# A change to a kernel

A Trainium2 kernel in raw Bass. Each change is traced through the code before it is run; then its result is given, and at the end why.

## The inputs

From the reference program:

~~~python
D_MODEL = 1024
BATCH = 1
SEQ = 1024
DEPTH = 1
MIX_WIDTH = D_MODEL
SB_HEADS = 8
SB_HEAD_DIM = 64
SB_WIDTH = SB_HEADS * SB_HEAD_DIM
SB_SCALE = SB_HEAD_DIM ** -0.5
MLA_HEADS = 4
QK_NOPE = 128
QK_ROPE = 64
V_DIM = 128
Q_LORA = 256
KV_LORA = 128
MLA_WIDTH = MLA_HEADS * V_DIM
MLA_SCALE = (QK_NOPE + QK_ROPE) ** -0.5
ROPE_BASE = 10000.0
IN_COLS = 3 * SB_WIDTH + Q_LORA + KV_LORA + QK_ROPE
D_FF = 4 * D_MODEL
BLOCK_Q = 128
NORM_EPS = 1e-6
_first_inputs = first_inputs
_narrow_inputs = first_inputs
DEPTH_2 = 2
BLOCK = 128
HEAD_DIM = 64
N_HEADS_FOX = 16
N_HEADS_DIL = 16
WIDTH_FOX = N_HEADS_FOX * HEAD_DIM
WIDTH_DIL = N_HEADS_DIL * HEAD_DIM
DIL_PATTERNS = ((128, 1), (512, 4), (2048, 16))
N_HEADS_RET = 4
RET_QK_DIM = 256
RET_V_DIM = 512
RET_CHUNK = 128
ROT_BASE = 10000.0
EPS = 1e-6
NEG = -1e30
N_EVEN = (DEPTH_2 + 1) // 2
N_ODD = DEPTH_2 // 2
EVEN_IN = 4 * WIDTH_FOX + N_HEADS_FOX + 4 * WIDTH_DIL
EVEN_MIX = WIDTH_FOX + WIDTH_DIL
f32 = jnp.float32
def setup_inputs(seed=0):
    out = dict(first_inputs(seed))
    for name, value in second_inputs(seed + 1).items():
        if name != "x":
            out[name + "_2"] = value
    return out
def setup_inputs(seed=0):
    import zlib
    import numpy as np
    out = dict(_drawn_inputs(seed))
    spreads = {}
    factors = {'even_norm_2': 8.0, 'even_b_f_2': 3.947, 'odd_norm_2': 64.0, 'final_norm_2': 7.38}
    for name, (base, spread) in spreads.items():
        noise = np.random.default_rng([zlib.crc32(name.encode()), seed]).standard_normal(out[name].shape)
        drawn = base * np.exp(spread * noise) if base else spread * noise
        out[name] = __import__('jax').numpy.asarray(drawn.astype(out[name].dtype))
    for name, factor in factors.items():
        out[name] = (out[name] * factor).astype(out[name].dtype)
    return out
~~~

## The kernel

This version passes the check below. Parts that the changes do not touch are left out, as marked.

~~~python
from contextlib import ExitStack
import numpy as np
import concourse.bass as bass
from concourse import mybir
ALU = mybir.AluOpType
ACT = mybir.ActivationFunctionType
F32 = mybir.dt.float32
FR = mybir.dt.float32r
BF16 = mybir.dt.bfloat16
I32 = mybir.dt.int32
P = 128
SEQ = 1024
D = 1024
KT = D // P
TT = SEQ // P
# ... lines 16 to 30 left out
RET_HEADS, RET_QK, RET_V = 4, 256, 512
# ... lines 32 to 39 left out
        self.sem = sem
        self.base = 0
    def at(self, v):
        return v + self.base
    def close(self, counts):
        self.base += counts
def shape_tables():
# ... lines 47 to 50 left out
    times = ((dist >= 0) & (dist <= 128)) * 1 + ((dist >= 0) & (dist <= 512) & (dist % 4 == 0)) * 1 \
# ... lines 52 to 65 left out
def program(nc, x, positions, attn_norm_g, w_in, q_a_norm_g, w_q_b, kv_a_norm_g, w_kv_b, sb_out_norm_g,
# ... lines 67 to 76 left out
    ps = top.enter_context(nc.psum_tensor("ps", [P, 8, HALF], F32))
# ... lines 78 to 100 left out
    dense_out = sem("dense_out")
    added = sem("added")
# ... lines 103 to 111 left out
    scores_ready = sem("scores_ready")
# ... lines 113 to 123 left out
    soft_act = sem("soft_act")
# ... lines 125 to 163 left out
    UH = sb0("u_hi", [P, KT, SEQ], FR)
    UL = sb0("u_lo", [P, KT, SEQ], FR)
    ident = sb0("ident", [P, P])
# ... lines 167 to 179 left out
    flat = lambda g: g.rearrange("a n -> (a n)")
    one = lambda g: g.rearrange("a k n -> (a k) n")
# ... lines 182 to 184 left out
    with nc.Block() as block:
# ... lines 186 to 198 left out
        def _(pool):
            nc.gpsimd.memset(ident[:], 0.0).then_inc(step_pool.sem, 1)
# ... lines 201 to 211 left out
            nc.gpsimd.tensor_copy(ident16[:], ident[:]).then_inc(step_pool.sem, 1)
# ... lines 213 to 237 left out
    def norm_stage(stage, segments, src=None, resident=None, dest=None, in_place=False, hi=None, lo=None, save=None,
                   ahead=None, opening=True, beside=None):
# ... lines 240 to 258 left out
        with block:
# ... lines 260 to 292 left out
            def _(act):
# ... lines 294 to 302 left out
                if turning:
                    for t in range(TT):
                        for g in range(ng):
                            n = ng * t + g
                            act.wait_ge(turned.sem, turned.at(n + 1))
                            nc.scalar.activation(hi[place(t, g)], banks(n), ACT.Copy).then_inc(hi_done.sem, 1)
            @block.vector
            def _(dve):
# ... lines 311 to 341 left out
                for t in range(TT):
                    if turning:
                        for g in range(ng):
                            n = ng * t + g
                            dve.wait_ge(hi_done.sem, hi_done.at(n + 1))
                            nc.vector.tensor_tensor(lo[place(t, g)], banks(n), hi[place(t, g)].bitcast(F32),
# ... lines 348 to 351 left out
            def _(pe):
                if ahead is not None:
                    w_open_pe(pe, ahead[0], opening)
                if turning:
                    for t in range(TT):
                        pe.wait_ge(normed.sem, normed.at(t + 1))
                        for g in range(ng):
# ... lines 359 to 361 left out
                            for c, k in enumerate(groups[g]):
                                last = nc.tensor.transpose(ps[:, n % 4, c * P:c * P + P],
                                                           xn[:, t % 2, k * P:k * P + P], ident[:])
# ... lines 365 to 378 left out
            lo_done.close(ng * TT)
        if dest is not None:
            for m in h_out:
# ... lines 382 to 388 stand in the diff
        W = sum(w for _, w, _ in segments)
        NK = W // P
        GROUPS = (range(0, TT // 2), range(TT // 2, TT))
        GT_ = TT // 2
        xt = resident if src is None else sb("x", [P, TT, W])
        NG = NK + len(more) * KT
        gain_rows = sb("gain_rows", [NG, P])
        gains = gain_cols if more else sb("gains", [P, NK])
        loads = ns + len(more)
# ... lines 398 to 400 left out
        scaled = sb("scaled", [P, TT, ns, P]) if diagonal is None else diagonal
# ... lines 402 to 405 left out
        def bank(n):
            return ps[:, n % 8, :]
# ... lines 408 to 411 left out
        with block:
            @block.sync
            def _(sp):
# ... lines 415 to 417 left out
                for i, g in enumerate(more):
# ... lines 419 to 425 left out
                if ahead is not None:
                    w, per, unit = ahead
# ... lines 428 to 433 left out
            def _(pool):
                if ahead is not None:
                    w, per, unit = ahead
# ... lines 437 to 440 left out
                if beside is not None:
                    beside(pool)
            @block.scalar
            def _(act):
# ... lines 445 to 464 left out
                nc.scalar.activation(gains[:], bank(7)[:, 0:NG], ACT.Copy).then_inc(gain_out.sem, 1)
# ... lines 466 to 468 left out
                for n in range(2 * NK):
                    act.wait_ge(turned.sem, turned.at(n + 1))
                    nc.scalar.activation(hi[place(n)], bank(n), ACT.Copy, scale=gains[:, n % NK:n % NK + 1])\
                        .then_inc(hi_done.sem, 1)
            @block.vector
            def _(dve):
# ... lines 475 to 507 left out
                def diagonals(g):
                    ss, v, ln, r, q = group_stat(g)
                    for i, t in enumerate(GROUPS[g]):
                        for s in range(ns):
                            last = nc.vector.tensor_scalar(scaled[:, t, s, :], ident[:], r[:, s, i:i + 1], None,
                                                           ALU.mult)
                        last.then_inc(normed.sem, 1)
                def lo_of(n):
                    k = n % NK
                    dve.wait_ge(hi_done.sem, hi_done.at(n + 1))
                    nc.vector.scalar_tensor_tensor(out=lo[place(n)], in0=bank(n), scalar=gains[:, k:k + 1],
                                                   in1=hi[place(n)].bitcast(F32), op0=ALU.mult, op1=ALU.subtract)\
# ... lines 520 to 528 left out
                        diagonals(1)
                    lo_of(n)
            @block.tensor
# ... lines 532 to 540 stand in the diff
                        pe.wait_ge(lo_done.sem, lo_done.at(n - 7))
                    for i, t in enumerate(GROUPS[g]):
                        if k == 0:
# ... lines 544 to 546 left out
                        last = nc.tensor.matmul(bank(n)[:, i * P:i * P + P], xt[:, t, k * P:k * P + P],
# ... lines 548 to 573 left out
    def turn_rows(pe, X, n):
# ... lines 575 to 577 left out
        for i, t in enumerate(TURN_GROUPS[g]):
            last = nc.tensor.transpose(turn_bank(n)[:, i * P:i * P + P], X[:, t, k * P:k * P + P], ident[:])
# ... lines 580 to 589 left out
    def turn_act(act, gain, twice=False):
# ... lines 591 to 596 left out
        for n in range(2 * KT):
# ... lines 598 to 603 left out
            nc.scalar.activation(UH[turn_place(n)], turn_bank(n), ACT.Copy, scale=gain_cols[:, k:k + 1])\
# ... lines 605 to 609 left out
    def turn_dve(dve, gain, twice=False):
        v, q = roots[:, 2, :], roots[:, 4, :]
        def lo_of(n):
            k = gain.start + n % KT
            dve.wait_ge(hi_done.sem, hi_done.at(n + 1))
            nc.vector.scalar_tensor_tensor(out=UL[turn_place(n)], in0=turn_bank(n), scalar=gain_cols[:, k:k + 1],
                                           in1=UH[turn_place(n)].bitcast(F32), op0=ALU.mult, op1=ALU.subtract)\
# ... lines 617 to 647 left out
        for t in range(TT):
            lo_of(KT + t)
            nc.vector.tensor_scalar(R[:, t * P:t * P + P], ident[:], ROOT[:, t:t + 1], None, ALU.mult)\
# ... lines 651 to 666 left out
    class Weights:
        def __init__(self, sb, slots, base=None):
# ... lines 669 to 671 left out
            hi = sb("w_hi", [P, slots - old, SEQ], FR)
            lo = sb("w_lo", [P, slots - old, SEQ], FR)
            self.raw, self.hi, self.lo = (Slots((parts.parts if base else []) + [t[:, s, :] for s in range(slots - old)])
                                          for parts, t in zip((base.raw, base.hi, base.lo) if base else (0, 0, 0),
                                                              (raw, hi, lo)))
    def w_load(sp, w, it, per, u, parts):
        sp.wait_ge(w_lo.sem, w_lo.at(it * per + u + 1))
        for dst, src in parts(w.raw[:, u % w.slots, :]):
# ... lines 680 to 682 left out
    def w_open_pe(pe, w, opening=True):
        pe.sem_inc(w_used.sem, w.slots - (1 if opening else 0))
# ... lines 685 to 688 left out
    def w_split(pool, w, it, per, u, loads=1, fresh=False, narrow=0):
# ... lines 690 to 695 left out
        raw, hi, lo = w.raw[:, s, :], w.hi[:, s, :], w.lo[:, s, :]
        if u < narrow:
            raw, hi, lo = apart(raw, RET_QK), together(hi, RET_QK), together(lo, RET_QK)
        nc.gpsimd.tensor_copy(hi, raw).then_inc(w_hi.sem, 1)
        pool.wait_ge(w_hi.sem, w_hi.at(it * per + u + 1))
        nc.gpsimd.tensor_tensor(lo, raw, hi.bitcast(F32), ALU.subtract).then_inc(w_lo.sem, 1)
    def w_arrived(pe, w, it, per, u):
        pe.wait_ge(w_lo.sem, w_lo.at(it * per + u + 1 + w.slots))
    def w_close(w, rounds, per, opening=True):
        w_lo.close(rounds * per + w.slots)
        w_used.close(rounds * per + w.slots - (1 if opening else 0))
# ... lines 707 to 709 left out
    def w_load_all(sp, w, rounds, per, unit, ahead):
        if not ahead:
# ... lines 712 to 721 left out
    def w_split_all(pool, w, rounds, per, ahead, narrow=0):
        if not ahead:
# ... lines 724 to 728 left out
        with pool.Fori(0, rounds - 1) as it:
            for v in range(w.slots, w.slots + per):
# ... lines 731 to 736 stand in the diff
        if opens:
            ins.then_inc(w_used.sem, 1)
        nc.tensor.matmul(dst, lh, rl, start=False, stop=False)
        return nc.tensor.matmul(dst, ll, rh, start=False, stop=last)
    def w_tiles(w, u):
        s = u % w.slots
        return lambda k: (w.hi[:, s, k * P:k * P + P], w.lo[:, s, k * P:k * P + P])
    def dense_unit(w, u, dst, half, opens=False):
        tiles = w_tiles(w, u)
        for k in range(KT):
            last = product(dst, tiles(k), (UH[:, k, half * HALF:(half + 1) * HALF],
                                           UL[:, k, half * HALF:(half + 1) * HALF]), k == 0, k == KT - 1,
# ... lines 749 to 755 left out
    def out_unit(weight):
        rows = weight.rearrange("(k p) n -> p k n", p=P)
        return lambda it, u: lambda raw: [(raw.rearrange("p (k c) -> p k c", c=HALF),
                                           rows[:, 2 * u:2 * u + 2, bass.ds(it * HALF, HALF)])]
# ... lines 760 to 783 left out
    def stick_stage(stage, rounds, weight, bases, w):
# ... lines 785 to 787 left out
        ND = 2 * per
# ... lines 789 to 797 left out
        Y = sb("y", [P, TT, P])
        SL = [ps[:, 0:2, :].rearrange("p b c -> p (b c)"), ps[:, 2:4, :].rearrange("p b c -> p (b c)")]
        SS = ps[:, 4, :]
# ... lines 801 to 806 stand in the diff
        LONG, SHORT = True, False
        def exists(c):
            return 0 <= c < NCY
# ... lines 810 to 834 left out
        PIECES = [1] * STEPS
        PIECES[2] = PIECES[5] = 2
        PIECES[22] = PIECES[23] = 0
        def eighths_at(h):
            n = sum(PIECES[:h % STEPS])
            return range(n, n + PIECES[h % STEPS])
        def main(hh):
            return slice(hh * SB_DIM, (hh + 1) * SB_DIM)
        def following(h):
            p = h // STEPS + 1
            return p if p < rounds else None
        block = nc.Block()
        with block:
# ... lines 848 to 853 left out
            def _(pool):
# ... lines 855 to 858 left out
                def split(p, u):
# ... lines 860 to 862 left out
                    pool.wait_ge(dense_done.sem, dense_done.at(ND * (p - 1) + 2 * u + 2))
                    pool.sem_inc(w_go.sem, 1)
                    nc.gpsimd.tensor_copy(w.hi[:, u, :], w.raw[:, u, :]).then_inc(w_hi.sem, 1)
                    pool.wait_ge(w_hi.sem, w_hi.at(per * p + u + 1))
                    nc.gpsimd.tensor_tensor(w.lo[:, u, :], w.raw[:, u, :], w.hi[:, u, :].bitcast(F32),
                                            ALU.subtract).then_inc(w_lo.sem, 1)
                    pool.wait_ge(w_lo.sem, w_lo.at(per * p + u + 1 + w.slots))
                def split_keys(p, hh):
# ... lines 871 to 874 left out
                    pool.wait_ge(dense_out.sem, dense_out.at(ND * p + 2))
# ... lines 876 to 896 left out
            def _(pe):
                def eighth(p, e, dst):
# ... lines 899 to 904 left out
                    for k in (2 * piece, 2 * piece + 1):
                        last = product(dst, tiles(k), (UH[:, k, at], UL[:, k, at]), k == 0, k == KT - 1)
                    if piece == 3:
                        last.then_inc(dense_done.sem, 1)
                def turn_v(p, g):
                    pe.wait_ge(dense_out.sem, dense_out.at(ND * p + ND))
                    if g:
                        pe.wait_ge(v_out_dve.sem, v_out_dve.at(2 * p + 1))
                    for c in range(4):
                        t = 4 * g + c
                        last = nc.tensor.transpose(DENSE[:, c * P:c * P + P], VN[:, t * P:t * P + P], ident[:])
# ... lines 916 to 934 left out
                def turn(h):
# ... lines 936 to 940 left out
                    for i, j in enumerate(js):
                        last = nc.tensor.transpose(T[:, i * P:i * P + P], probs_of(long, c)[:, j * P:j * P + P], ident[:])
                    last.then_inc(probs_turned.sem, 1)
                def weigh(h):
# ... lines 945 to 947 left out
                    if h % STEPS == 0:
# ... lines 949 to 956 left out
                for e in range(4 * ND):
                    eighth(0, e, ps[:, e // 4, :])
                pe.wait_ge(dense_out.sem, dense_out.at(ND))
                pe.wait_ge(step_pool.sem, step_pool.at(2))
                scores(LONG, 0)
# ... lines 962 to 968 stand in the diff
                    turn(h)
                    if k == 0 and exists(c + 2):
                        scores(LONG, c + 2)
                    if k == 2 and exists(c + 1):
# ... lines 973 to 978 stand in the diff
                            if e == 0:
                                pe.wait_ge(v_out_dve.sem, v_out_dve.at(2 * nxt))
                        eighth(nxt, e, DENSE)
                    if k == 1:
                        weigh(h - 1)
# ... lines 984 to 989 stand in the diff
                    u, half = n // 2, n % 2
                    if p and half == 0:
                        if u == 0:
                            act.wait_ge(doubled.sem, doubled.at(4 * p))
                        elif u == 1:
# ... lines 995 to 997 left out
                    act.wait_ge(dense_done.sem, dense_done.at(ND * p + n + 1))
                    nc.scalar.activation(NEXT[u][:, half * HALF:(half + 1) * HALF], src, ACT.Copy,
                                         scale=SB_DIM ** -0.5 if u == 1 else 1.0).then_inc(dense_out.sem, 1)
                def split_of(p, hh, i):
# ... lines 1002 to 1005 left out
                    act.wait_ge(dense_out.sem, dense_out.at(ND * p + 2 + 2 * i))
# ... lines 1007 to 1024 left out
                def probs_out(h):
# ... lines 1026 to 1030 left out
                    nc.scalar.activation(PT[:, h % RING, 0:n], T[:, 0:n], ACT.Copy).then_inc(probs_out_act.sem, 1)
# ... lines 1032 to 1044 left out
                for n in range(ND):
# ... lines 1046 to 1048 left out
                    elif n == 3:
# ... lines 1050 to 1056 left out
                for h in range(3 * NCY):
                    c, k = divmod(h, 3)
                    nxt = following(h)
                    s = h % STEPS
                    if nxt and s:
                        for e in eighths_at(h - 1):
                            if e % 4 == 3:
                                take_half(nxt, e // 4, DENSE)
# ... lines 1065 to 1084 left out
            def _(dve):
# ... lines 1086 to 1091 left out
                def v_rows(p, g):
                    dve.wait_ge(v_turned.sem, v_turned.at(2 * p + g + 1))
                    nc.vector.tensor_copy(V[:, p % 2, 4 * g:4 * g + 4, :],
                                          DENSE.rearrange("p (t c) -> p t c", c=P)).then_inc(v_out_dve.sem, 1)
# ... lines 1096 to 1152 left out
    def even_stage(stage, kinds, rounds, weight, bases, b_f, w, after, X):
# ... lines 1154 to 1186 left out
        S = [ps[:, 0:2, :].rearrange("p b c -> p (b c)"), ps[:, 2:4, :].rearrange("p b c -> p (b c)")]
        T = [ps[:, 4, :], ps[:, 5, :]]
        O = ps[:, 6, :]
        HALF_BANK = (7, 1, 3, 7, 7, 1, 3, 7)
        ND = 8
# ... lines 1192 to 1228 left out
        with block:
# ... lines 1230 to 1265 left out
            def _(pool):
# ... lines 1267 to 1270 left out
                def split(pair, u):
                    s = u % w.slots
                    pool.wait_ge(w_raw[s].sem, w_raw[s].at((pair * 2 + u // 2 + 1) * 16))
                    pool.wait_ge(dense_done.sem, dense_done.at(ND * pair + 2 * u - 2))
                    pool.sem_inc(w_go.sem, 1)
                    nc.gpsimd.tensor_copy(w.hi[:, s, :], w.raw[:, s, :]).then_inc(w_hi.sem, 1)
# ... lines 1277 to 1286 left out
                def split_ahead(u):
                    pool.wait_ge(w_raw[u].sem, w_raw[u].at(total * 2 * 16 + 16))
                    pool.sem_inc(w_go.sem, 1)
                    nc.gpsimd.tensor_copy(w.hi[:, u, :], w.raw[:, u, :]).then_inc(w_hi.sem, 1)
# ... lines 1291 to 1293 left out
                def attend(kind, nxt, it, left):
                    if not nxt:
                        pool.wait_ge(dense_done.sem, dense_done.at(ND * total))
# ... lines 1297 to 1327 left out
            def _(pe):
# ... lines 1329 to 1345 left out
                def turn_v(pair, g, bank):
                    if g == 0:
                        pe.wait_ge(dense_out.sem, dense_out.at(ND * pair + 6))
                    for c in range(4):
                        t = 4 * g + c
                        last = nc.tensor.transpose(bank[:, c * P:c * P + P], VN[:, t * P:t * P + P], ident[:])
                    last.then_inc(v_turned.sem, 1)
                def scores(kind, pair, g, i, more):
# ... lines 1354 to 1360 left out
                    if qt in (4, 5) and hh == 0:
                        pe.wait_ge(dense_out.sem, dense_out.at(ND * pair + {4: 6, 5: 7}[qt]))
                        if qt == 4:
                            pe.wait_ge(v_out_dve.sem, v_out_dve.at(2 * pair + 2))
                    if qt in (4, 5) and hh == 1 and more:
                        pe.wait_ge(dense_out.sem, dense_out.at(ND * (pair + 1) + {4: 2, 5: 3}[qt]))
# ... lines 1367 to 1377 left out
                def turn(pair, n, more):
                    g, j = steps[n]
                    if n == first[g] and more:
                        pe.wait_ge(probs_ready.sem, probs_ready.at(NS * pair + HALF_TILES * (g + 1)))
                    elif n == first[g]:
# ... lines 1383 to 1389 left out
                    for i, qt in enumerate(tiles_of(g)):
                        if qt >= j:
                            at = offs[g % 2][i] + j * P
                            last = nc.tensor.transpose(T[n % 2][:, i * P:i * P + P], PB[g % 2][:, at:at + P],
                                                       ident[:])
# ... lines 1395 to 1408 left out
                def attend(kind, nxt, it, left):
                    for n in range(NP):
# ... lines 1411 to 1418 left out
                        for g, i in scored(n):
                            if g:
                                scores(kind, it, g, i, nxt)
                            elif nxt:
                                scores(nxt, it + 1, g, i, nxt)
                        for e in eighths_at(n) if nxt else ():
                            half = e // 4
                            if e % 4 == 0:
                                if HALF_BANK[half] == 7:
                                    before = {0: 0, 3: 1, 4: 4, 7: 5}[half]
                                    pe.wait_ge(dense_out.sem, dense_out.at(ND * (it + 1) + before))
                                else:
# ... lines 1431 to 1436 stand in the diff
                    weigh(it, NP - 1)
                def forget():
                    pe.wait_ge(forget_w.sem, forget_w.at(2))
                    hi, lo = (f.rearrange("p b c -> p (b c)") for f in (f_hi, f_lo))
                    for half in range(2):
                        at = slice(half * HALF, (half + 1) * HALF)
                        for k in range(KT):
                            of = slice(k * P, (k + 1) * P)
                            last = product(ps[:, 6 + half, :], (hi[:, of], lo[:, of]), (UH[:, k, at], UL[:, k, at]),
# ... lines 1446 to 1450 left out
                for n in range(ND):
# ... lines 1452 to 1456 left out
                    if n >= 4:
                        pe.wait_ge(dense_out.sem, dense_out.at(n - 3))
                    for piece in range(4):
                        eighth(0, 4 * n + piece, ps[:, n % 4, :], n < 2)
                turn_v(0, 0, T[0])
                turn_v(0, 1, T[1])
                pe.wait_ge(dense_out.sem, dense_out.at(ND))
                pe.wait_ge(step_pool.sem, step_pool.at(2))
                for i in range(HALF_TILES):
# ... lines 1466 to 1471 stand in the diff
                def bias_in(pair, hh):
                    act.dma_start(bias[:, hh, :], NC[bass.ds(2 * pair + hh, 1), :].rearrange("a t -> (a t)")
                                  .partition_broadcast(P)).then_inc(bias_ready[hh].sem, 16)
# ... lines 1475 to 1478 left out
                def v_hi(pair, g, bank):
# ... lines 1480 to 1482 left out
                    rows = bank.rearrange("p (t c) -> p t c", c=P)
# ... lines 1484 to 1486 left out
                def gate(pair, i):
                    if i == 0:
                        act.wait_ge(dense_out.sem, dense_out.at(ND * pair + ND))
# ... lines 1490 to 1492 left out
                    elif i == 1:
                        act.wait_ge(gate_exp.sem, gate_exp.at(4 * pair + 1))
                        ins = nc.scalar.activation(GE[:], GE[:], ACT.Exp, scale=-1.0)
                    elif i == 2:
# ... lines 1497 to 1514 left out
                def probs_hi(pair, n):
# ... lines 1516 to 1519 left out
                    nc.scalar.activation(PTH[:, n % RING, c0:HALF], T[n % 2][:, c0:HALF], ACT.Copy)\
# ... lines 1521 to 1534 left out
                def attend(kind, nxt, it, left):
                    for n in range(NP):
# ... lines 1537 to 1556 left out
                        if n in SPLIT_ACT and nxt:
                            hh, i = SPLIT_ACT[n]
                            if i == 0:
                                act.wait_ge(scores_ready.sem, scores_ready.at(NS * it + TT * (hh + 1)))
                                act.wait_ge(dense_out.sem, dense_out.at(ND * (it + 1) + 2))
                            elif i == 1:
                                act.wait_ge(dense_out.sem, dense_out.at(ND * (it + 1) + 4))
# ... lines 1564 to 1580 left out
                for hh in range(2):
                    for i in range(3):
                        if hh == 0 and i == 0:
                            act.wait_ge(dense_out.sem, dense_out.at(4))
# ... lines 1585 to 1604 left out
            def _(dve):
                def take_half(pair, n, bank):
# ... lines 1607 to 1615 left out
                    dve.wait_ge(dense_done.sem, dense_done.at(ND * pair + n + 1))
                    nc.vector.scalar_tensor_tensor(out=NEXT[u][:, at], in0=ps[:, bank, :],
                                                   scalar=SB_DIM ** -0.5 if u == 0 else 1.0, in1=R[:, at],
                                                   op0=ALU.mult, op1=ALU.mult).then_inc(dense_out.sem, 1)
# ... lines 1620 to 1771 left out
        dense_done.close(ND * total)
        dense_out.close(ND * total)
# ... lines 1774 to 1795 left out
    def low_stage(stage, weight, C, KR, RC, RS, kept, load_after):
# ... lines 1797 to 1820 left out
        with block:
# ... lines 1822 to 1832 left out
                w_open_pool(pool, w)
                for u in range(5):
                    w_split(pool, w, 0, 5, u, loads[u])
# ... lines 1836 to 1841 stand in the diff
                        n = 2 * u + half
                        if n >= 6:
                            pe.wait_ge(dense_out.sem, dense_out.at(n - 5))
                        dense_unit(w, u, ps[:, n % 6, :], half).then_inc(dense_done.sem, 1)
                pe.wait_ge(dense_out.sem, dense_out.at(6))
                for t in range(TT):
                    if t >= 2:
                        pe.wait_ge(hi_done.sem, hi_done.at(t - 1))
                    for u in range(3):
                        last = nc.tensor.transpose(ps[:, 6 + t % 2, u * P:u * P + P], CT[:, u, t * P:t * P + P],
                                                   ident[:])
                    last.then_inc(turned.sem, 1)
            @block.scalar
            def _(act):
# ... lines 1856 to 1859 left out
                for n in range(6):
                    u, half = n // 2, n % 2
                    act.wait_ge(dense_done.sem, dense_done.at(n + 1))
                    nc.scalar.activation(CT[:, u, half * HALF:half * HALF + HALF], ps[:, n % 6, :], ACT.Copy)\
                        .then_inc(dense_out.sem, 1)
# ... lines 1865 to 1927 left out
    def latent_weights(raw, WH, WL, XH, XL):
        QW = MLA_HEADS * (NOPE + ROPE)
        hr = ROPE // 2
        def load(sp):
            sp.dma_start(raw[:, 0:2 * QW].rearrange("p (k n) -> p k n", k=2),
                         one(w_q_b).rearrange("(k p) n -> p k n", p=P)).then_inc(table_in.sem, 16)
            sp.dma_start(raw[:, 2 * QW:], one(w_kv_b)).then_inc(table_in.sem, 16)
# ... lines 1935 to 1950 left out
    def heads_stage(stage, CH, CL, WH, WL, XH, XL, KR, RC, RS, QR, TR, QN, KN, QRP, KRH, KRL, V):
# ... lines 1952 to 1961 left out
        for it in range(2):
# ... lines 1963 to 1972 left out
        def wait_taken(engine, n):
# ... lines 1974 to 1976 left out
            else:
                engine.wait_ge(dense_out.sem, dense_out.at(PLAIN.index(n) + 1))
# ... lines 1979 to 1981 left out
        with block:
# ... lines 1983 to 2005 left out
            def _(act):
                nc.scalar.activation(KRH, KR[:], ACT.Copy).then_inc(split_hi.sem, 1)
                def take(n):
# ... lines 2009 to 2013 left out
                    nc.scalar.activation(dst, ps[:, n % BANKS, :], ACT.Copy).then_inc(dense_out.sem, 1)
# ... lines 2015 to 2058 left out
    def latent_stage(stage, QN, KN, QRP, KRH, KRL, V, rows, x, g_sb):
# ... lines 2060 to 2074 left out
        T = [ps[:, 3, :], ps[:, 4, :]]
# ... lines 2076 to 2112 left out
        with block:
# ... lines 2114 to 2225 left out
            def _(dve):
# ... lines 2227 to 2243 left out
                def probs_out(h):
# ... lines 2245 to 2249 left out
                    nc.vector.tensor_copy(PT[:, h % RING, 0:n], T[h % 2][:, 0:n]).then_inc(probs_out_dve.sem, 1)
# ... lines 2251 to 2325 left out
    def rows_hi(act, buffers, k):
        act.wait_ge(y_raw[k % 2].sem, y_raw[k % 2].at(16 * (k // 2 + 1)))
        nc.scalar.activation(UH[:, k, :], buffers[k % 2], ACT.Copy).then_inc(rows_hi_done.sem, 1)
    def rows_lo(engine, ops, buffers, k):
        engine.wait_ge(rows_hi_done.sem, rows_hi_done.at(k + 1))
        ops.tensor_tensor(UL[:, k, :], buffers[k % 2], UH[:, k, :].bitcast(F32), ALU.subtract)\
# ... lines 2332 to 2337 left out
    def split_following(pool, w, u, own, used, narrow=False):
# ... lines 2339 to 2344 left out
        raw, hi, lo = w.raw[:, u, :], w.hi[:, u, :], w.lo[:, u, :]
        if narrow:
            raw, hi, lo = apart(raw, RET_QK), together(hi, RET_QK), together(lo, RET_QK)
        nc.gpsimd.tensor_copy(hi, raw).then_inc(w_hi.sem, 1)
        pool.wait_ge(w_hi.sem, w_hi.at(own + u + 1))
        nc.gpsimd.tensor_tensor(lo, raw, hi.bitcast(F32), ALU.subtract).then_inc(w_lo.sem, 1)
    def out_stage(stage, ktiles, weight, residual, X, from_dram, w, ahead, before_loads=None, squared=False, save=None,
# ... lines 2352 to 2362 left out
        def y(k):
            return (UH[:, k, :], UL[:, k, :]) if k < KT else (MH[:, k - KT, :], ML[:, k - KT, :])
        block = nc.Block()
        with block:
            @block.sync
            def _(sp):
                if first_gain is not None:
                    sp.dma_start(first_gains[:], first_gain.partition_broadcast(P)).then_inc(gain_in.sem, 16)
                w_load_all(sp, w, 2, per, out_unit(weight), ahead)
# ... lines 2372 to 2376 left out
                if save is not None:
                    rows = save.rearrange("(t p) d -> p t d", p=P)
                    for i in range(4):
                        sp.wait_ge(added.sem, added.at(2 * TT + 2 * i + 2))
                        sp.dma_start(rows[:, 2 * i:2 * i + 2, :], X[:, 2 * i:2 * i + 2, :]).then_inc(saved.sem, 16)
            @block.gpsimd
            def _(pool):
                w_split_all(pool, w, 2, per, ahead)
# ... lines 2385 to 2388 left out
            def _(pe):
                if not ahead:
                    w_open_pe(pe, w)
                for it in range(2):
                    for u in range(per):
                        w_arrived(pe, w, it, per, u)
                        for kk in range(2):
# ... lines 2396 to 2399 left out
                            rhs = (w.hi[:, s, kk * HALF:(kk + 1) * HALF], w.lo[:, s, kk * HALF:(kk + 1) * HALF])
                            for t in range(TT):
                                if k == 0:
                                    pe.wait_ge(added.sem, added.at(TT * it + t + 1))
                                yh, yl = y(k)
                                last = product(ps[:, t, :], (yh[:, t * P:t * P + P], yl[:, t * P:t * P + P]), rhs,
# ... lines 2406 to 2411 stand in the diff
                    if k >= READY + 2:
                        act.wait_ge(lo_done.sem, lo_done.at(k - READY - 1))
                    act.dma_start(yraw[:, k % 2, :], YT[k, :, :]).then_inc(y_raw[k % 2].sem, 16)
# ... lines 2415 to 2425 left out
                for m in range(2 * TT if squared else 0):
                    half, t = divmod(m, TT)
                    act.wait_ge(added.sem, added.at(TT + m + 1))
# ... lines 2429 to 2433 left out
            def _(dve):
                dve.sem_inc(added.sem, TT)
# ... lines 2436 to 2448 left out
                with dve.Fori(0, 2) as it:
                    for t in range(TT):
# ... lines 2451 to 2453 left out
                        nc.vector.tensor_tensor(x_at, ps[:, t, :], x_at, ALU.add).then_inc(added.sem, 1)
        w_close(w, 2, per)
        dense_done.close(2 * TT)
        added.close(3 * TT)
# ... lines 2458 to 2470 left out
    def mlp_stage(stage, up, down, h, w, few, save, first_gain, following):
# ... lines 2472 to 2476 left out
        XH = sb("hid_hi", [P, GT_, SEQ], FR)
        XL = sb("hid_lo", [P, GT_, SEQ], FR)
# ... lines 2479 to 2486 left out
        with block:
            @block.sync
            def _(sp):
# ... lines 2490 to 2499 left out
                for i in range(4):
                    sp.wait_ge(added.sem, added.at(4 + 16 * (rounds - 1) + TT + 2 * i + 2))
                    sp.dma_start(rows[:, 2 * i:2 * i + 2, :], h[:, 2 * i:2 * i + 2, :]).then_inc(saved.sem, 16)
            @block.gpsimd
            def _(pool):
# ... lines 2505 to 2511 left out
                for u in range(few.slots):
# ... lines 2513 to 2515 left out
                    nc.gpsimd.tensor_copy(w.hi[:, u, :], w.raw[:, u, :]).then_inc(w_hi.sem, 1)
                    pool.wait_ge(w_hi.sem, w_hi.at(total + u + 1))
                    nc.gpsimd.tensor_tensor(w.lo[:, u, :], w.raw[:, u, :], w.hi[:, u, :].bitcast(F32),
                                            ALU.subtract).then_inc(w_lo.sem, 1)
            @block.tensor
            def _(pe):
# ... lines 2522 to 2524 left out
                for it in range(rounds):
                    for u in range(GT_):
                        w_arrived(pe, w, it, per, u)
                        for half in range(2):
# ... lines 2529 to 2533 left out
                            else:
                                tiles = w_tiles(w, 0)
                                at = slice(half * HALF, (half + 1) * HALF)
                                for k in range(KT):
                                    turn_arrived(pe, half, k)
                                    last = product(ps[:, n, :], tiles(k), (UH[:, k, at], UL[:, k, at]), k == 0,
# ... lines 2540 to 2545 left out
                    for half in range(2):
                        first = GT_ + 2 * half
                        for t0 in range(0, TT, 4):
                            for k in range(GT_):
# ... lines 2550 to 2555 left out
                                for t in range(t0, t0 + 4):
                                    if k == 0:
                                        pe.wait_ge(added.sem, added.at(16 * it + half * TT + t + 1))
                                    at = slice((k % 2) * HALF, (k % 2 + 1) * HALF)
                                    opens = (t == 0 and k == 0) or (t == TT - 4 and k == 2)
                                    last = product(ps[:, 4 + t % 4, :],
                                                   (XH[:, k, t * P:t * P + P], XL[:, k, t * P:t * P + P]),
# ... lines 2563 to 2568 stand in the diff
                act.wait_ge(gain_in.sem, gain_in.at(16))
                nc.scalar.activation(first_gains[:], first_gains[:], ACT.Square).then_inc(gain_out.sem, 1)
                with act.Fori(0, rounds) as it:
# ... lines 2572 to 2576 left out
                for m in range(2 * TT):
                    half, t = divmod(m, TT)
                    act.wait_ge(added.sem, added.at(4 + 16 * (rounds - 1) + m + 1))
# ... lines 2580 to 2584 left out
            def _(dve):
# ... lines 2586 to 2599 left out
                def one_round(it, ends):
# ... lines 2601 to 2611 left out
                    for half in range(2):
                        for t in range(TT):
# ... lines 2614 to 2616 left out
                            nc.vector.tensor_tensor(v, ps[:, 4 + t % 4, :], v, ALU.add).then_inc(added.sem, 1)
                            if ends and half * TT + t >= RING:
                                scaled_square(half * TT + t - RING)
                dve.sem_inc(added.sem, 4)
# ... lines 2621 to 2634 left out
        added.close(4 + 16 * rounds)
# ... lines 2636 to 2641 left out
    def retention_stage(stage, weight, w, after, X):
# ... lines 2643 to 2662 left out
        S = [ps[:, 0:2, :].rearrange("p b c -> p (b c)"), ps[:, 2:4, :].rearrange("p b c -> p (b c)")]
        block = nc.Block()
        with block:
# ... lines 2666 to 2677 left out
            def _(pool):
# ... lines 2679 to 2684 left out
                for u in range(w.slots):
                    pool.wait_ge(w_raw[u].sem, w_raw[u].at(RET_HEADS * per // w.slots * 16 + 16))
                    pool.sem_inc(w_go.sem, 1)
                    nc.gpsimd.tensor_copy(w.hi[:, u, :], w.raw[:, u, :]).then_inc(w_hi.sem, 1)
# ... lines 2689 to 2694 left out
            def _(pe):
# ... lines 2696 to 2709 left out
                def narrow_turning():
                    w_arrived(pe, w, 0, per, 0)
                    for half in range(2):
                        for parity in range(2):
                            at = slice(half * HALF, half * HALF + HALF)
                            for k in range(4):
                                turn_arrived(pe, half, k)
                                wc = slice(k * RET_QK + parity * P, k * RET_QK + parity * P + P)
                                product(ps[:, 2 * parity + half, :], (w.hi[:, 0, wc], w.lo[:, 0, wc]),
                                        (UH[:, k, at], UL[:, k, at]), k == 0, False,
# ... lines 2720 to 2727 left out
                for it in range(RET_HEADS):
# ... lines 2729 to 2734 left out
                    def values(u):
                        w_arrived(pe, w, it, per, u)
                        s = u % w.slots
                        for kk in range(2):
                            k = 2 * (u - 4) + kk
                            rhs = (w.hi[:, s, kk * RET_V:(kk + 1) * RET_V], w.lo[:, s, kk * RET_V:(kk + 1) * RET_V])
                            for t in TOKENS:
# ... lines 2742 to 2744 left out
                                last = product(ps[:, t, :], (UH[:, k, at], UL[:, k, at]), rhs, k == 0, k == KT - 1,
# ... lines 2746 to 2748 left out
                    def wide(u):
                        w_arrived(pe, w, it, per, u)
                        for half in range(2):
                            n = 2 * (u - 8) + half
                            pe.wait_ge(dense_out.sem, dense_out.at(8 * it + TOKENS.index(n) + 1))
# ... lines 2754 to 2770 left out
                    def turn_y(i):
# ... lines 2772 to 2774 left out
                        for c in range(NV):
                            last = nc.tensor.transpose(ps[:, 4 + i % 2, c * P:c * P + P],
                                                       YN[:, i % 2, c * P:c * P + P], ident[:])
# ... lines 2778 to 2780 left out
                    for i in range(TT):
# ... lines 2782 to 2792 left out
                            scores(i + 2)
                        if i >= 1:
# ... lines 2795 to 2801 stand in the diff
                turn_act(act, GAIN_ODD)
                for it in range(RET_HEADS):
                    act.dma_start(DEC[:], tables["decay"][bass.ds(it, 1), :, :].rearrange("a p c -> (a p) c"))\
                        .then_inc(table_in.sem, 16)
                    for i, t in enumerate(TOKENS):
                        act.wait_ge(dense_done.sem, dense_done.at(24 * it + 8 + i + 1))
                        nc.scalar.activation(V[:, t, :], ps[:, t, :], ACT.Copy, scale=ROOT[:, t:t + 1])\
                            .then_inc(dense_out.sem, 1)
# ... lines 2810 to 2931 left out
        dense_out.close(8 * R_)
# ... lines 2933 to 2947 left out
        ctx = ExitStack()
        return ctx, Weights(allocator(ctx, stage), slots, base)
    bases = [SB_WIDTH, 0, 2 * SB_WIDTH]
# ... lines 2951 to 2957 stand in the diff
    residual = ExitStack()
    X = residual.enter_context(nc.sbuf_tensor("residual_1", [P, TT, D], F32))
    C = X[:, 0:3, :].rearrange("p a b -> p (a b)").rearrange("p (t c) -> p t c", t=TT)
    RC, RS, QR, TR = (X[:, i, :] for i in range(3, 7))
    raw = X[:, 5:8, :].rearrange("p a b -> p (a b)")[:, 0:LATENT_COLS]
    WH, WL = (U[:, 0:3, :].rearrange("p a b -> p (a b)")[:, 0:LATENT_COLS] for U in (UH, UL))
    XH, XL = (U[:, 3, :].rearrange("p (i j k c) -> p i j k c", i=2, j=2, k=2) for U in (UH, UL))
    QRP = UH[:, KT // 2:, :]
    KRH, KRL = UL[:, 4, :], UL[:, 5, :]
# ... lines 2967 to 2969 left out
    load_raw, split_raw = latent_weights(raw, WH, WL, XH, XL)
    low_stage("low", one(w_in), C, KR, RC, RS, w, load_raw)
    QN = sbm("qn", [P, MLA_HEADS, SEQ])
    KN = sbm("kn", [P, MLA_HEADS, SEQ])
# ... lines 2974 to 2987 stand in the diff
    held.close()
    even_stage("even", ["fox", "dil"], PAIRS, one(even_w_in), even_bases, even_b_f.rearrange("a n -> n a"), w,
               out_unit(one(even_w_out)), X)
# ... lines 2991 to 2993 left out
    out_stage("we", 2 * PAIRS, one(even_w_out), H, X, True, w, True, rows_are_stored, squared=True, save=H,
              first_gain=final_norm_g, following=ret_unit(one(odd_w_in)), narrow=True)
    retention_stage("ret", one(odd_w_in), w, out_unit(one(odd_w_out)), X)
    out_stage("wr", 2 * PAIRS, one(odd_w_out), H, X, True, w, True, rows_are_stored)
# ... lines 2998 to 3001 left out
_INS = ["x", "positions", "attn_norm_g", "w_in", "q_a_norm_g", "w_q_b", "kv_a_norm_g", "w_kv_b", "sb_out_norm_g",
        "mla_out_norm_g", "w_o", "mlp_norm_g", "w_up", "w_down", "final_norm_g", "even_norm_2", "even_w_in_2",
# ... lines 3004 to 3019 left out
~~~

## The check

Each version is built for the chip and then run in the instruction-level simulator with its race detector on. The run must end, and the outputs must be finite and agree with the reference within bounds. A version can fail by a data race, a semaphore race, a deadlock, NaN or inf, wrong values, a read of memory that it has not written, or a refusal by the build. The simulator fills memory that was never written with NaN and refuses most reads of bytes that still belong to an earlier tile.

## Change 1, to the kernel above

~~~diff
--- before.py
+++ after.py
@@ -382,7 +382,7 @@
                 m.close(16 * (TT // 2))
         ctx.close()
     def turn_norm_stage(stage, segments, hi, lo, src=None, resident=None, save=None, ahead=None, opening=True,
-                        beside=None, diagonal=None, more=()):
+                        beside=None, diagonal=None, more=(), idle=(0, 0)):
         ctx = ExitStack()
         sb = allocator(ctx, stage)
         ns = len(segments)
@@ -532,9 +532,11 @@
             def _(pe):
                 if ahead is not None:
                     w_open_pe(pe, ahead[0], opening)
+                turn_ident(bank(7)[:, 0:P], idle[0])
                 pe.wait_ge(gain_in.sem, gain_in.at(16 * loads))
                 nc.tensor.transpose(bank(7)[:, 0:NG], gain_rows[:], ident[0:NG, 0:NG]).then_inc(gain_turned.sem, 1)
                 pe.wait_ge(gain_out.sem, gain_out.at(1))
+                turn_ident(bank(7)[:, 0:P], idle[1])
                 for n in range(2 * NK):
                     g, k = divmod(n, NK)
                     if n >= 8:
@@ -731,6 +733,9 @@
                 w_split(pool, w, it if v < per else it + 1, per, v % per, narrow=narrow)
         for u in range(w.slots, per):
             w_split(pool, w, rounds - 1, per, u, narrow=narrow)
+    def turn_ident(dst, times):
+        for _ in range(times):
+            nc.tensor.transpose(dst, ident[:], ident[:])
     def product(dst, lhs, rhs, first, last, opens=False):
         (lh, ll), (rh, rl) = lhs, rhs
         ins = nc.tensor.matmul(dst, lh, rh, start=first, stop=False)
@@ -801,6 +806,7 @@
         T = ps[:, 5, :]
         O = ps[:, 6, :]
         DENSE = ps[:, 7, :]
+        SPARE = ps[:, 1, 3 * P:4 * P]
         CYCLES = 8
         NCY = CYCLES * rounds
         STEPS = 3 * CYCLES
@@ -962,7 +968,9 @@
                 scores(LONG, 1)
                 scores(SHORT, 0)
                 turn_v(0, 0)
+                turn_ident(SPARE, 34)
                 turn_v(0, 1)
+                turn_ident(SPARE, 14)
                 for h in range(3 * NCY):
                     c, k = divmod(h, 3)
                     nxt = following(h)
@@ -973,6 +981,10 @@
                         scores(SHORT, c + 1)
                     if h and k != 1:
                         weigh(h - 1)
+                    if not nxt:
+                        turn_ident(SPARE, 6)
+                    elif h and h % STEPS == 0:
+                        turn_ident(SPARE, 18)
                     for e in eighths_at(h) if nxt else ():
                         if e % 4 == 0:
                             pe.wait_ge(dense_out.sem, dense_out.at(ND * nxt + e // 4))
@@ -984,6 +996,7 @@
                     if nxt and h % STEPS >= STEPS - 2:
                         turn_v(nxt, h % STEPS - (STEPS - 2))
                 weigh(3 * NCY - 1)
+                turn_ident(SPARE, 12)
             @block.scalar
             def _(act):
                 def take_half(p, n, src):
@@ -1431,6 +1444,10 @@
                                     taken = {1: 7, 2: 8, 5: 15, 6: 16}[half]
                                     pe.wait_ge(scores_taken.sem, scores_taken.at(NS * it + taken))
                             eighth(it + 1, e, ps[:, HALF_BANK[half], :])
+                        if not nxt and n >= 4:
+                            if n == 4:
+                                pe.wait_ge(dense_out.sem, dense_out.at(ND * it + ND))
+                            turn_ident(ps[:, 7, 0:P], 5)
                         if n >= 2:
                             weigh(it, n - 2)
                     weigh(it, NP - 2)
@@ -1466,6 +1483,7 @@
                     scores(kinds[0], 0, 0, i, True)
                 each_pair(pe, attend, True)
                 w_open_pe(pe, w)
+                turn_ident(ps[:, 7, 0:P], 8)
             @block.scalar
             def _(act):
                 act.dma_start(dilated[:], tables["dilated"]).then_inc(gain_in.sem, 16)
@@ -1836,6 +1854,7 @@
             @block.tensor
             def _(pe):
                 w_open_pe(pe, w, opening=False)
+                turn_ident(ps[:, 7, 0:P], 70)
                 for u in range(5):
                     w_arrived(pe, w, 0, 5, u)
                     for half in range(2):
@@ -2406,6 +2425,8 @@
                                                k == 0, k == ktiles - 1, kk == 0 and t == 0)
                                 if k == ktiles - 1:
                                     last.then_inc(dense_done.sem, 1)
+                pe.wait_ge(added.sem, added.at(2 * TT + 1))
+                turn_ident(ps[:, 0, 0:P], 9)
             @block.scalar
             def _(act):
                 def y_load(k):
@@ -2563,6 +2584,7 @@
                                                    (w.hi[:, s, at], w.lo[:, s, at]), k == 0, k == GT_ - 1, opens)
                                     if k == GT_ - 1:
                                         last.then_inc(pv_done.sem, 1)
+                turn_ident(ps[:, 0, 0:P], 34)
             @block.scalar
             def _(act):
                 turn_act(act, GAIN_MLP)
@@ -2795,7 +2817,10 @@
                             turn_y(i - 1)
                     if it + 1 < RET_HEADS:
                         narrow(it + 1, 0)
+                    else:
+                        turn_ident(ps[:, 0, 0:P], 20)
                     turn_y(TT - 1)
+                turn_ident(ps[:, 0, 0:P], 10)
                 w_open_pe(pe, w)
             @block.scalar
             def _(act):
@@ -2951,7 +2976,7 @@
     even_bases = [[i * WIDTH for i in range(4)], [DIL_BASE + i * WIDTH for i in range(4)]]
     held, w = weights_for("sb", 3)
     turn_norm_stage("n1", [(0, D, flat(attn_norm_g))], src=x2, hi=UH, lo=UL, ahead=(w, 3, pair_unit(one(w_in), bases)),
-               opening=False, more=(flat(mlp_norm_g), final_norm_g, flat(even_norm), flat(odd_norm)))
+               opening=False, idle=(0, 50), more=(flat(mlp_norm_g), final_norm_g, flat(even_norm), flat(odd_norm)))
     stick_stage("sb", SB_HEADS // 2, one(w_in), bases, w)
     held.close()
     kept, w = weights_for("kept", 2)
@@ -2974,14 +2999,14 @@
     V = sbm("v", [P, TT, MLA_HEADS * V_DIM])
     with nc.sbuf_tensor("c_hi", [P, 3, SEQ], FR) as CH, nc.sbuf_tensor("c_lo", [P, 3, SEQ], FR) as CL:
         turn_norm_stage("nc", [(0, Q_LORA, flat(q_a_norm_g)), (Q_LORA, KV_LORA, flat(kv_a_norm_g))], resident=C,
-                   hi=CH, lo=CL, beside=split_raw,
+                   hi=CH, lo=CL, beside=split_raw, idle=(10, 55),
                         diagonal=V[:, :, 0:2 * P].rearrange("p t (s c) -> p t s c", c=P))
         step_pool.close(2)
         heads_stage("heads", CH, CL, WH, WL, XH, XL, KR, RC, RS, QR, TR[:, 0:HALF], QN, KN, QRP, KRH, KRL, V)
     latent_stage("mla", QN, KN, QRP, KRH, KRL, V, X[:, :, SB_WIDTH:], X[:, :, 0:SB_WIDTH], flat(sb_out_norm_g))
     mla.close()
     turn_norm_stage("no", [(0, SB_WIDTH, flat(mla_out_norm_g))], resident=X[:, :, SB_WIDTH:],
-                    hi=UH[:, KT // 2:, :], lo=UL[:, KT // 2:, :], ahead=(w, KT // 2, out_unit(one(w_o))))
+                    hi=UH[:, KT // 2:, :], lo=UL[:, KT // 2:, :], ahead=(w, KT // 2, out_unit(one(w_o))), idle=(10, 14))
     out_stage("wo", KT, one(w_o), x2, X, False, w, True, squared=True, following=mlp_unit(one(w_up), one(w_down)))
     held, w4 = weights_for("mlp", 4, w)
     mlp_stage("mlp", one(w_up), one(w_down), X, w4, w, H, final_norm_g, pair_unit(one(even_w_in), even_bases[0]))
~~~

### Trace

1. The hunks, in order.
- `turn_norm_stage` gains `idle=(0, 0)`.
- Its PE program gets `turn_ident(bank(7)[:, 0:P], idle[0])` before the gain transpose and `idle[1]` after the `gain_out` wait: bank 7, columns 0:128.
- New `turn_ident`: `transpose(dst, ident, ident)`, with no wait and no increment.
- `stick_stage`: `SPARE = ps[:, 1, 384:512]`, inside `SL[0]`; written in the prologue (34, 14), in the loop (6 or 18) and at the end (12).
- `even_stage`: bank 7 in the last `attend` from n = 4, behind a new `dense_out` wait; 8 more at the end.
- `low_stage`: 70 into bank 7 at the start.
- `out_stage`: wait on `added.at(2*TT+1)`, then 9 into bank 0.
- `mlp_stage`: 34 into bank 0 at the end.
- `retention_stage`: 20 and 10 into bank 0.
- Callers: idle (0, 50) for n1, (10, 55) for nc, (10, 14) for no.

2. Operands. `ident` is a [128,128] fp32 SBUF tile and each destination is 128 fp32 columns, 512 bytes, within one PSUM bank; a transpose writes its input dtype, 4 bytes here. SPARE starts at byte 1536 and ends at 2048. `ident` is written by the Pool in the first block, before any stage. No semaphore count changes, since no increment is added.

3. Written-bits. The Trainium skill (PSUM — Partial Sum Buffer) states that a first-flagged matmul clears the bits of its whole bank on the quadrants written. An idle transpose may therefore break an open accumulation group in the same bank. It also states that two engines on one bank and quadrant collide even at disjoint columns. Both questions apply at each site.

4. `turn_norm_stage`, idle[1]. ACT reads `bank(7)[:, 0:NG]` with `.then_inc(gain_out.sem, 1)`, and `pe.wait_ge(gain_out.sem, gain_out.at(1))` precedes the idle writes. The next real write of bank 7 is n = 7, later on PE. The Trainium skill (TensorE: Matmul & The Clock Gate) states that matmuls start and finish in program order. ACT reads bank 7 only after `turned.at(8)`. With NK = 3 for nc, n runs 0..5 and bank 7 is never used again. With NK = 4 for no, n = 7 is the last trip, and its matmuls overwrite columns i*P.

5. idle[0]. It writes bank 7 columns 0:128 before the gain transpose, which overwrites 0:NG and increments `gain_turned`. ACT's wait before line 465 is left out; the increment completes after the idle writes by PE order. Readers of bank 7 from `low_stage` and `latent_stage` belong to earlier blocks, and the passing gain transpose already writes this bank after a DMA wait only. The block exit is thus what orders both.

6. `stick_stage` prologue. `eighth(0, e, ps[:, e // 4, :])` with per = 3, ND = 6 uses banks 0..5, so bank 1 is read by `take_half(0, 1)`. `pe.wait_ge(dense_out.sem, dense_out.at(ND))` orders that read before any SPARE write.

7. SPARE against the scores. `SL[0]` spans banks 0 and 1, 1024 columns, and SPARE is columns 896:1024, key tile 7. After `scores(LONG, 0)` and `scores(LONG, 1)` the idle writes carry no wait. Does any engine read bank 1 then, or do scores occupy tile 7 of `SL[0]`? There are 8 cycles for 2 heads, so 4 cycles a head, each with a long and a short row. Long rows are then tiles 4..7, 640 to 1024 keys wide. If c % 2 picks the buffer, tile 7 falls to c % 4 = 3 and `SL[1]`, while `SL[0]` holds at most 896 columns, which ends exactly at SPARE. The reverse order would put tile 7 in `SL[0]`. The mapping (lines 810-834) and the `scores` and reader bodies are left out.

8. Under the first mapping the bytes are disjoint, but any long row over 512 keys reaches into bank 1, columns 512:640 or 512:896. ACT or DVE must read these while PE continues. At c = 0 the long scores are signalled, then `turn_v(0, 0)` runs, whose `dense_out.at(ND)` wait is already met, then 34 transposes write bank 1. `turn_v(0, 1)` waits on `v_out_dve` only, which covers bank 7. No printed wait places the reader of `SL[0]` before or after these 34 writes. In the loop the same holds: at h = 24, 48 and 72 there are 18 writes, and for h = 72..95 `not nxt` gives 6 writes each step. At h = 72 that is 6 rather than 18, as the `if` comes first. At k = 0 with c even they follow `scores(LONG, c + 2)`, where it exists, directly, just as bank 1 is handed to its reader. This is the same-bank condition of step 3, with bytes that may not overlap. Whether the simulator's detector reports disjoint columns of a bank, the Trainium skill does not say. The score groups are closed inside `scores`, so the bits do no harm.

9. `even_stage`. `HALF_BANK[7] = 7` is the last dense half. DVE's `take_half` increments `dense_out` once a half, so `ND*it + ND` means all 8 halves of this pair were read; for it = total-1 that equals the closed count `ND*total`, so it is reachable. With no `nxt`, no eighth writes bank 7. In-loop `turn_v` banks and the `forget` readers are left out; the prologue uses `T`. The final 8 follow the same wait.

10. `low_stage`. Dense units use banks n % 6, and bank 7 is first written at t = 1 by later PE transposes, so the 70 writes meet no reader.

11. `out_stage`. `added` starts at 8. Round 0 brings it to 9..16, and round 1, t = 0, the last read of bank 0, gives 17 = 2*TT+1. The total is 24, so the wait is met. Each increment comes from DVE in order. Bank 0's group is closed and read before the idle writes.

12. `mlp_stage`. Down products use banks 4..7 and read `XH`, `XL`, which derive from the up banks `ps[:, n % 4, :]`. PE has therefore waited on results produced after bank 0 was read; those waits are left out.

13. `retention_stage`. Bank 0 is part of `S[0]`, last used by score tile 6. The 20 writes take the place of `narrow(it + 1, 0)`, which by `narrow_turning`'s pattern writes banks 0..3; any waits inside `narrow` do not come along. By then PE has run step i = 7 and `turn_y(6)`, which consumes rows built from tile 6's scores, so that read is ordered transitively.

14. Weighing. Eight sites close on a printed wait or on a data chain. No deadlock or count fault appears. The riskiest access is SPARE: no line orders the prologue's 34 writes to it against the readers of the scores in bank 1, and only column disjointness, 896 as the end of the long row in `SL[0]`, protects them. The check names PSUM bank conflicts as races, and a long row read from banks 0:2 overlaps unordered PE writes on many trips. The forecast is a data race in `stick_stage`, with a pass as the alternative if only bytes are compared.

Verdict before the run: it fails with a data race (chance of passing: 42 in 100).

### Result

The version failed with a data race.

~~~text
PsumBankConflict: PSUM bank conflict (core 0): Activation READ(ps) and the earlier PE WRITE(ps) both use PSUM bank 1, partitions 0-31, and nothing orders them: the earlier instruction is PE instruction #283 and engine Activation is only synchronized with PE instructions through #264.
Prior Instruction I-750 :  PE Matmult out=[dt.float32@ps_set+896:[[4096, 128], [1, 128]]] in=[dt.float32@all_ident_set:[[128, 128], [1, 128]], dt.float32@all_ident_set:[[128, 128], [1, 128]]] start_tensor_calc=True stop_tensor_calc=True is_transpose=True tile_size=(128, 128) tile_position=(0, 0) 
Current Instruction I-2679 : ACT Activation wait:S[scores_ready]>=1 out=[dt.float32@sb_soft_long_set:[[2048, 128], [1, 640]]] in=[dt.float32@ps_set:[[4096, 128], [1, 640]], 0, 1, 0] func=ActivationFunctionType.Abs  update:S[soft_act]++1
~~~

## Trying a fix

Step 8 found it: PE #283 is a SPARE transpose at element 896, while Activation, synchronized through #264, reads 0:640 of the same bank 1. The idle writes need a readerless bank: T in the prologue after `dense_out.at(ND)`, then bank 7 behind the round's last `v_out_dve`.

~~~diff
--- before.py
+++ after.py
@@ -807,5 +807,5 @@
         O = ps[:, 6, :]
         DENSE = ps[:, 7, :]
-        SPARE = ps[:, 1, 3 * P:4 * P]
+        SPARE = DENSE[:, 0:P]
         CYCLES = 8
         NCY = CYCLES * rounds
@@ -969,7 +969,7 @@
                 scores(SHORT, 0)
                 turn_v(0, 0)
-                turn_ident(SPARE, 34)
+                turn_ident(T[:, 0:P], 34)
                 turn_v(0, 1)
-                turn_ident(SPARE, 14)
+                turn_ident(T[:, 0:P], 14)
                 for h in range(3 * NCY):
                     c, k = divmod(h, 3)
@@ -982,4 +982,6 @@
                     if h and k != 1:
                         weigh(h - 1)
+                    if h and h % STEPS == 0:
+                        pe.wait_ge(v_out_dve.sem, v_out_dve.at(2 * (h // STEPS + 1)))
                     if not nxt:
                         turn_ident(SPARE, 6)
~~~

Bank 5 has no reader between `dense_out.at(ND)` and `turn(0)`. At h = 24 and 48 the new wait repeats the one at `e == 0`; at h = 72 it asks for the eighth and last count, after which bank 7 goes unused. The risk there is a DVE order that delays `v_rows`, a deadlock, though earlier rounds wait at the same place. The idle writes of later stages, partly behind left-out lines, could show a hidden second conflict. Chance of passing: 80 in 100.

The patched version passed the check.

The pass confirms that no idle write meets a reader of its bank and that the new wait ends in no deadlock; it was not run on a chip. The patch cures the fault and keeps every idle count. It gives up overlap: at h = 24, 48 and 72 the fillers follow the DVE copy of `v_rows`. "bank 7 goes unused" is false: the patch's own fillers write it until the end. "0:640 of the same bank 1" is false too: the read covers elements 0:640 of `ps`, of which 0:512 lie in bank 0 and only 512:640 in bank 1. That bank 5 has no reader before `turn(0)`, and bank 7 none after the last `v_out_dve`, rests partly on left-out lines of ACT and DVE, so only the pass bears it out.

## Why change 1 failed

The rule is per bank, not per byte: the Trainium skill (PSUM — Partial Sum Buffer) says two engines on one bank and quadrant collide even at disjoint columns, with an error status and wrong reads, so a run on a chip would end with that error when the two overlap in time. Before the change, once the prologue's dense halves were taken, PE likely wrote bank 1 only through `scores`, whose left-out waits likely ordered each reader.

The trace in hindsight. The forecast was right, and step 8 decided it. One count there is false: "at h = 24, 48 and 72 there are 18 writes"; the 18 come at 24 and 48, and h = 72 gets 6, as the step itself then says. Step 8 also says the idle writes at k = 0 follow `scores(LONG, c + 2)` directly, but `weigh(h - 1)` stands between them; and `turn_v(0, 1)` waits on `dense_out` as well as `v_out_dve`, a wait already met. Step 14 says the check names PSUM bank conflicts as races; the printed check does not name them, and only the result shows that they count so. Its "Eight sites" is a miscount: nine calls of `turn_ident` stand outside `stick_stage`, and by steps 5 and 10 two of them, `idle[0]` and the 70 in `low_stage`, close on neither a printed wait nor a data chain. Step 7 guessed the row widths from left-out lines; the message confirms 640 columns for the first read and leaves the 896 bound open. Step 8's doubt about disjoint columns is settled: the detector reports by bank. Steps 5, 9, 12 and 13 rested on left-out lines; those sites stand unchanged in the patched version, which passed.

To carry over. When PE writes are added to a PSUM bank, even into unused columns, check every ScalarE or VectorE access to the whole bank on those quadrants, including reads that span two banks, and find what orders each one: a wait, a chain of waits or the end of a block. Unused columns of a live bank give no protection.
